# A change to a kernel

A Trainium2 kernel in Tile. Each change is traced through the code before it is run; then its result is given, and at the end why.

## The reference

~~~python
import jax, jax.numpy as jnp
from jax import lax
import numpy as np
D_MODEL = 2048
BATCH = 1
SEQ = 256
DEPTH = 1
HEAD_DIM = 128
N_FOX = 6
N_SB = 6
N_MEM = 4
N_MEM_TOK = 256
D_FF = 5632
CONV_W = 3
BLOCK_Q = 128
N_BRANCH = 3
EPS = 1e-6
FOX_W = N_FOX * HEAD_DIM
SB_W = N_SB * HEAD_DIM
MEM_W = N_MEM * HEAD_DIM
IN_COLS = 3 * FOX_W + N_FOX + 3 * SB_W + MEM_W + N_BRANCH * D_MODEL
kernel_name = 'fox_stickbreak_memory_gated_hybrid'
def rms_norm(t, g):
    tf = t.astype(jnp.float32)
    y = tf * lax.rsqrt(jnp.mean(tf * tf, axis=-1, keepdims=True) + EPS)
    return (y * g.astype(jnp.float32)).astype(t.dtype)
def split_heads(t, n):
    b, s, _ = t.shape
    return t.reshape(b, s, n, HEAD_DIM).transpose(0, 2, 1, 3)
def merge_heads(t):
    b, h, s, d = t.shape
    return t.transpose(0, 2, 1, 3).reshape(b, s, h * d)
def to_blocks(t):
    b, h, s = t.shape[:3]
    nb = s // BLOCK_Q
    t = t.reshape((b, h, nb, BLOCK_Q) + t.shape[3:])
    return jnp.moveaxis(t, 2, 0)
def from_blocks(t):
    nb, b, h, q, d = t.shape
    return jnp.moveaxis(t, 0, 2).reshape(b, h, nb * q, d)
def forgetting_attention(q, k, v, log_f):
    s_len = q.shape[2]
    scale = HEAD_DIM ** -0.5
    c = jnp.cumsum(log_f, axis=-1)
    key_pos = jnp.arange(s_len)
    def block(args):
        q_blk, c_blk, i = args
        q_pos = i * BLOCK_Q + jnp.arange(BLOCK_Q)
        s = jnp.einsum('bhqd,bhkd->bhqk', q_blk, k).astype(jnp.float32) * scale
        s = s + c_blk[..., :, None] - c[..., None, :]
        s = jnp.where(key_pos[None, :] <= q_pos[:, None], s, -jnp.inf)
        p = jax.nn.softmax(s, axis=-1)
        return jnp.einsum('bhqk,bhkd->bhqd', p.astype(v.dtype), v)
    nb = s_len // BLOCK_Q
    out = lax.map(block, (to_blocks(q), to_blocks(c), jnp.arange(nb)))
    return from_blocks(out)
def stick_breaking_attention(q, k, v):
    s_len = q.shape[2]
    scale = HEAD_DIM ** -0.5
    key_pos = jnp.arange(s_len)
    def block(args):
        q_blk, i = args
        q_pos = i * BLOCK_Q + jnp.arange(BLOCK_Q)
        z = jnp.einsum('bhqd,bhkd->bhqk', q_blk, k).astype(jnp.float32) * scale
        before = key_pos[None, :] < q_pos[:, None]
        log_beta = jax.nn.log_sigmoid(z)
        log_1m = jnp.where(before, log_beta - z, 0.0)
        log_remain = lax.cumsum(log_1m, axis=log_1m.ndim - 1, reverse=True) - log_1m
        a = jnp.where(before, jnp.exp(log_beta + log_remain), 0.0)
        return jnp.einsum('bhqk,bhkd->bhqd', a.astype(v.dtype), v)
    nb = s_len // BLOCK_Q
    out = lax.map(block, (to_blocks(q), jnp.arange(nb)))
    return from_blocks(out)
def memory_attention(q, k, v):
    s = jnp.einsum('bhqd,bhmd->bhqm', q, k).astype(jnp.float32) * (HEAD_DIM ** -0.5)
    p = jax.nn.softmax(s, axis=-1)
    return jnp.einsum('bhqm,bhmd->bhqd', p.astype(v.dtype), v)
def causal_depthwise_conv(u, w, b):
    c = u.shape[-1]
    y = lax.conv_general_dilated(u, w[:, None, :], window_strides=(1,),
                                 padding=[(CONV_W - 1, 0)],
                                 dimension_numbers=('NWC', 'WIO', 'NWC'),
                                 feature_group_count=c)
    return y + b
def setup_inputs(seed: int = 0) -> dict:
    key = jax.random.key(seed)
    ks = jax.random.split(key, 24)
    f32 = jnp.float32
    nrm = lambda k, shape, fan_in: jax.random.normal(k, shape, f32) * (fan_in ** -0.5)
    gain = lambda k, shape: 1.0 + 0.05 * jax.random.normal(k, shape, f32)
    x = jax.random.normal(ks[0], (BATCH, SEQ, D_MODEL), f32)
    mem = jax.random.normal(ks[1], (BATCH, N_MEM_TOK, D_MODEL), f32)
    b_forget = (jnp.linspace(1.0, 6.0, N_FOX, dtype=f32)[None, :]
                + 0.1 * jax.random.normal(ks[4], (DEPTH, N_FOX), f32))
    return {
        'x': x,
        'mem': mem,
        'g_mix': gain(ks[2], (DEPTH, D_MODEL)),
        'w_in': nrm(ks[3], (DEPTH, D_MODEL, IN_COLS), D_MODEL),
        'b_forget': b_forget,
        'g_q_fox': gain(ks[5], (DEPTH, HEAD_DIM)),
        'g_k_fox': gain(ks[6], (DEPTH, HEAD_DIM)),
        'g_mem': gain(ks[7], (DEPTH, D_MODEL)),
        'w_mem_kv': nrm(ks[8], (DEPTH, D_MODEL, 2 * MEM_W), D_MODEL),
        'g_q_mem': gain(ks[9], (DEPTH, HEAD_DIM)),
        'g_k_mem': gain(ks[10], (DEPTH, HEAD_DIM)),
        'w_br_fox': nrm(ks[11], (DEPTH, FOX_W, D_MODEL), FOX_W),
        'w_br_sb': nrm(ks[12], (DEPTH, SB_W, D_MODEL), SB_W),
        'w_br_mem': nrm(ks[13], (DEPTH, MEM_W, D_MODEL), MEM_W),
        'b_gate': 0.01 * jax.random.normal(ks[14], (DEPTH, N_BRANCH, D_MODEL), f32),
        'w_out': nrm(ks[15], (DEPTH, D_MODEL, D_MODEL), D_MODEL),
        'g_ffn': gain(ks[16], (DEPTH, D_MODEL)),
        'w_up': nrm(ks[17], (DEPTH, D_MODEL, 2 * D_FF), D_MODEL),
        'conv_w': nrm(ks[18], (DEPTH, CONV_W, 2 * D_FF), CONV_W),
        'conv_b': 0.01 * jax.random.normal(ks[19], (DEPTH, 2 * D_FF), f32),
        'w_down': nrm(ks[20], (DEPTH, D_FF, D_MODEL), D_FF),
    }
def reference(x, mem, g_mix, w_in, b_forget, g_q_fox, g_k_fox, g_mem, w_mem_kv,
              g_q_mem, g_k_mem, w_br_fox, w_br_sb, w_br_mem, b_gate, w_out,
              g_ffn, w_up, conv_w, conv_b, w_down):
    b, s, _ = x.shape
    cuts = np.cumsum([FOX_W, FOX_W, FOX_W, N_FOX, SB_W, SB_W, SB_W, MEM_W]).tolist()
    for l in range(DEPTH):
        h = rms_norm(x, g_mix[l])
        proj = h @ w_in[l]
        fq, fk, fv, f_logit, sq, sk, sv, mq, gates = jnp.split(proj, cuts, axis=-1)
        qa = rms_norm(split_heads(fq, N_FOX), g_q_fox[l])
        ka = rms_norm(split_heads(fk, N_FOX), g_k_fox[l])
        va = split_heads(fv, N_FOX)
        log_f = jax.nn.log_sigmoid(f_logit.astype(jnp.float32) + b_forget[l].astype(jnp.float32))
        o_fox = merge_heads(forgetting_attention(qa, ka, va, log_f.transpose(0, 2, 1)))
        o_sb = merge_heads(stick_breaking_attention(split_heads(sq, N_SB), split_heads(sk, N_SB),
                                                    split_heads(sv, N_SB)))
        mkv = rms_norm(mem, g_mem[l]) @ w_mem_kv[l]
        mk, mv = jnp.split(mkv, 2, axis=-1)
        qm = rms_norm(split_heads(mq, N_MEM), g_q_mem[l])
        km = rms_norm(split_heads(mk, N_MEM), g_k_mem[l])
        o_mem = merge_heads(memory_attention(qm, km, split_heads(mv, N_MEM)))
        g = jax.nn.sigmoid(gates.reshape(b, s, N_BRANCH, D_MODEL) + b_gate[l])
        merged = (g[:, :, 0] * (o_fox @ w_br_fox[l])
                  + g[:, :, 1] * (o_sb @ w_br_sb[l])
                  + g[:, :, 2] * (o_mem @ w_br_mem[l]))
        x = x + merged @ w_out[l]
        h2 = rms_norm(x, g_ffn[l])
        u = causal_depthwise_conv(h2 @ w_up[l], conv_w[l], conv_b[l])
        u_gate, u_val = jnp.split(u, 2, axis=-1)
        x = x + (jax.nn.silu(u_gate) * u_val) @ w_down[l]
    return x
_drawn_inputs = setup_inputs
def setup_inputs(seed=0):
    import zlib
    import numpy as np
    out = dict(_drawn_inputs(seed))
    spreads = {}
    factors = {'g_q_fox': 6.513,
     'g_k_fox': 7.273,
     'g_mem': 8.0,
     'g_q_mem': 8.0,
     'g_k_mem': 8.0,
     'b_gate': 8.0,
     'conv_b': 29.339,
     'g_ffn': 5.923}
    for name, (base, spread) in spreads.items():
        noise = np.random.default_rng([zlib.crc32(name.encode()), seed]).standard_normal(out[name].shape)
        drawn = base * np.exp(spread * noise) if base else spread * noise
        out[name] = __import__('jax').numpy.asarray(drawn.astype(out[name].dtype))
    for name, factor in factors.items():
        out[name] = (out[name] * factor).astype(out[name].dtype)
    return out
~~~

## The kernel

This version passes the check below. Parts that the changes do not touch are left out, as marked.

~~~python
from collections import deque
from contextlib import ExitStack
import concourse.bass as bass
import concourse.tile as tile
from concourse import mybir
from concourse.masks import make_identity
from concourse._compat import with_exitstack
F32 = mybir.dt.float32
F32R = mybir.dt.float32r
AF = mybir.ActivationFunctionType
ALU = mybir.AluOpType
AX = mybir.AxisListType
P = 128
S = 256
NT = S // P
D = 2048
KT = D // P
HD = 128
N_FOX, N_SB, N_MEM = 6, 6, 4
FOX_W, SB_W, MEM_W = N_FOX * HD, N_SB * HD, N_MEM * HD
D_FF = 5632
FT = D_FF // P
EPS = 1e-6
SCALE = HD ** -0.5
NEG = -3.0e38
C_LOGIT = 3 * FOX_W
C_SB = C_LOGIT + N_FOX
C_MQ = C_SB + 3 * SB_W
C_GATE = C_MQ + MEM_W
PIECE = 1024
WBUFS = 4
SBUFS = 4
BLOCKS = 14
WINDOW = 2
PLANS = ("eeeee" + "se" + "sse" + "ssse" + "sse" + "ss" + "eee", "e" + "ssse" * 4 + "sssee")
FORM_AHEAD = (13.0, 6.0, 3.0)
ALL_FOUR = {(0, p) for p in (2, 4, 5, 7, 9)} | {(1, p) for p in range(15) if p % 3}
AHEAD = 2
GATE_PLANS = (("e" * 8, "essessee", "essessee"), ("eeesssee", "essessee", "essessee"))
GATE_SEVENS = 4
EARLY = (
    (0, 1, 1), (0, 1, 3), (0, 2, 1), (0, 2, 3), (1, 0, 1), (1, 0, 2), (1, 1, 1), (1, 1, 3), (1, 2, 1), (1, 2, 3),
    (0, 3, 1), (0, 3, 2), (1, 3, 0), (1, 3, 1), (1, 3, 2),
)
EARLY_AT = (4, 9, 14, 20, 26, 32, 38, 50, 56, 62, 68, 74, 80, 92, 94)
OUT_PLANS = ("eeesssee", "eessseee")
OUT_SEVENS = 3
NSEVEN = tuple(plan.count("s") for plan in PLANS)
# ... lines 49 to 74 left out
):
    nc = tc.nc
    nc.scalar.preload_act_table_set("natural_log_exp_and_others")
    cst = ctx.enter_context(tc.tile_pool(name="cst", bufs=1))
    wp = ctx.enter_context(tc.tile_pool(name="wp", bufs=WBUFS))
    xt_pool = ctx.enter_context(tc.tile_pool(name="xt_pool", bufs=1))
    sm = ctx.enter_context(tc.tile_pool(name="sm", bufs=4))
    idle = cst.tile([P, 384], mybir.dt.bfloat16, name="idle")
    nc.vector.memset(idle, 0.0)
    sm_pad = sm.tile([P, 160], F32, tag="pad", bufs=1, name="sm_pad")
    nc.gpsimd.memset(sm_pad, 0.0)
    ppx = ctx.enter_context(ExitStack())
    pp = ppx.enter_context(tc.tile_pool(name="pp", bufs=8, space=bass.MemoryType.PSUM))
    xrs = ctx.enter_context(ExitStack())
    xrp = xrs.enter_context(tc.tile_pool(name="xrp", bufs=1, side="right", reuse_waits="tile"))
    dram = ctx.enter_context(tc.tile_pool(name="dram", bufs=1, space=bass.MemoryType.DRAM))
    pp2 = []
    def bank(name):
        if pp2:
            return two_banks(name)[:, 0]
        return pp.tile([P, 512], F32, tag="bank", name=name)
    spare = bank("spare")
    def keep_busy(n):
        for _ in range(n):
            tc.keep_in_program_order(
                nc.tensor.matmul(spare[:, :384], lhsT=idle[:, :P], rhs=idle, start=True, stop=True)
            )
    waiting, active, window = deque(), [], [WINDOW]
    def later(gen):
        waiting.append(gen)
    def tick():
        if not pinned[0]:
            more_sums()
        while waiting and len(active) < window[0]:
            active.append([waiting.popleft(), 0])
        for a in list(active):
            if a[1] > 0:
                a[1] -= 1
                continue
            try:
                a[1] = next(a[0]) or 0
            except StopIteration:
                active.remove(a)
    issued = set()
    extras, early, since = [], list(EARLY), [0]
    def more_sums():
        since[0] += 1
        if since[0] in EARLY_AT:
            extras.append([early_sum(*early.pop(0)), 0])
        for a in list(extras):
            if a[1] > 0:
                a[1] -= 1
                continue
            try:
                a[1] = next(a[0]) or 0
            except StopIteration:
                extras.remove(a)
    def until(*names):
        while not issued.issuperset(names):
            yield
    def finish():
        while waiting or active:
            tick()
    pinned, in_order = [True], [False]
    def pin(ins):
        if pinned[0]:
            tc.keep_in_program_order(ins)
    def piece(src, a, n, name):
        raw = wp.tile([P, PIECE], F32, tag="raw", name=f"raw_{name}")
        hi = wp.tile([P, PIECE], F32R, tag="hi", bufs=SBUFS, name=f"hi_{name}")
        lo = wp.tile([P, PIECE], F32R, tag="lo", bufs=SBUFS, name=f"lo_{name}")
# ... lines 146 to 155 left out
    def passes(o, xk, t, wh, wl, first, last):
        xh = xk[:, t * P : (t + 1) * P]
        xl = xk[:, S + t * P : S + (t + 1) * P]
        nc.tensor.matmul(o, lhsT=xh, rhs=wh, start=first, stop=False)
        nc.tensor.matmul(o, lhsT=xl, rhs=wh, start=False, stop=False)
        nc.tensor.matmul(o, lhsT=xh, rhs=wl, start=False, stop=last)
    def product(x_of, w, nk, n0, n, name):
        ps = [bank(f"{name}_{t}") for t in range(NT)]
        wv = w.rearrange("(k p) n -> p k n", p=P)
        for k in range(0, nk, 2):
            a = min(2, nk - k)
            wh, wl = piece(wv[:, k : k + a, n0 : n0 + n], a, n, f"{name}_{k}")
            order = [(j, t) for j in range(a) for t in range(NT)]
            if k + a == nk:
# ... lines 170 to 174 left out
    def split_to(dst, src):
        nc.scalar.copy(dst[:, :S], src)
        nc.vector.tensor_tensor(dst[:, S:], src, dst[:, :S].bitcast(F32), ALU.subtract)
# ... lines 178 to 202 left out
    ident = cst.tile([P, P], F32, name="ident")
    make_identity(nc, ident)
    xres = xrp.tile([P, NT, D], F32, name="xres")
    xv = x[0].rearrange("(t p) d -> p t d", p=P)
    mv = mem[0].rearrange("(t p) d -> p t d", p=P)
    memres = xt_pool.tile([P, NT, D], F32, tag="xt", name="memres")
    def load_rows(q, srcs, name):
        n = sum(r for _, r in srcs)
        rows = cst.tile([n, P], F32, name=f"rows_{name}")
        at_row = 0
        for src, r in srcs:
            q.dma_start(rows[at_row : at_row + r, :], src)
            at_row += r
        return rows
    def to_columns(rows, dst, name):
        n = rows.shape[0]
        ps = bank(f"cols_{name}")
        nc.tensor.transpose(ps[:, :n], rows, ident[:n, :n])
        pin(nc.vector.tensor_copy(dst, ps[:, :n]))
    tiles_of = lambda g: g.rearrange("(k p) -> k p", p=P)
    def mem_piece(k):
        pin(nc.sync.dma_start(memres[:, :, k * P : (k + 2) * P], mv[:, :, k * P : (k + 2) * P]))
    rows_mem = load_rows(nc.scalar, [(tiles_of(g_mem[0]), KT)], "mem")
    mem_piece(0)
    bfor = cst.tile([P, N_FOX], F32, name="bfor")
    ones = cst.tile([P, P], F32, name="ones")
    nc.gpsimd.memset(ones, 1.0)
    upto = cst.tile([P, P], F32, name="upto")
# ... lines 231 to 233 left out
    after = cst.tile([P, P], F32, name="after")
    nc.gpsimd.affine_select(
        after, ones, pattern=[[-1, P]], compare_op=ALU.is_gt, fill=0.0, base=0, channel_multiplier=1
    )
    qscale = cst.tile([P, 1], F32, name="qscale")
    nc.vector.memset(qscale, SCALE)
    keep_busy(7)
    gmem_c = cst.tile([P, KT], F32, name="gmem_c")
    to_columns(rows_mem, gmem_c, "mem")
    gmix_c = cst.tile([P, 2 * KT + 4], F32, name="gmix_c")
# ... lines 244 to 246 left out
    gh = cst.tile([P, 4], F32, name="gh")
    taps = cst.tile([P, 4, 2 * FT], F32, name="taps")
# ... lines 249 to 267 left out
    def rsqrt_mean(dst, ss, n, count, name):
        a = sm.tile([P, 16], F32, tag="nwa", name=f"nwa_{name}")
        t = sm.tile([P, 16], F32, tag="nwt", name=f"nwt_{name}")
        y = sm.tile([P, 16], F32, tag="nwy", name=f"nwy_{name}")
        a, t, y = a[:, :n], t[:, :n], y[:, :n]
        nc.vector.tensor_scalar(a, ss, 1.0 / count, EPS, ALU.mult, ALU.add)
        nc.scalar.activation(t, a, AF.Ln)
        nc.scalar.activation(y, t, AF.Exp, scale=-0.5)
        nc.vector.tensor_tensor(t, y, y, ALU.mult)
        nc.vector.scalar_tensor_tensor(t, t, -0.5, a, ALU.mult, ALU.mult)
        nc.vector.scalar_tensor_tensor(dst, t, 1.5, y, ALU.add, ALU.mult)
    def square_part(ss, src, n, name):
        for t in range(NT):
            junk = sm.tile([P, 512], F32, tag="junk", bufs=2, name=f"junk_{name}_{t}_{n}")
            tc.keep_in_program_order(
                nc.scalar.activation(
                    junk, src[:, t, n * 512 : (n + 1) * 512], AF.Square, accum_out=ss[:, t, n : n + 1]
                )
            )
    def row_rstd(dst, ss, name):
        tot = sm.tile([P, NT], F32, tag="tot", name=f"tot_{name}")
        nc.vector.tensor_reduce(tot, ss, AX.X, ALU.add)
        rsqrt_mean(dst, tot, NT, D, name)
    rstd = cst.tile([P, NT], F32, name="rstd")
    rstd_m = cst.tile([P, NT], F32, name="rstd_m")
    rstd_f = cst.tile([P, NT], F32, name="rstd_f")
    ssm = cst.tile([P, NT, 4], F32, name="ssm")
    ssx = cst.tile([P, NT, 4], F32, name="ssx")
    ssf = cst.tile([P, NT, 4], F32, name="ssf")
    mix = ctx.enter_context(ExitStack())
    op = mix.enter_context(tc.tile_pool(name="op", bufs=1))
    bp = mix.enter_context(tc.tile_pool(name="bp", bufs=BLOCKS))
    gp = mix.enter_context(tc.tile_pool(name="gp", bufs=4))
    def block(name, dt=F32):
        return bp.tile([P, 1024], dt, tag="blk", name=name)
# ... lines 303 to 305 left out
    def early_sum(nn, b, p):
# ... lines 307 to 315 left out
        add = lambda o, i: nc.vector.tensor_tensor(o, o, i, ALU.add)
# ... lines 317 to 321 left out
        sums_of[nn, b, p] = [dram.tile([P, PIECE], F32, name=f"T{j}_{name}") for j in range(2)]
# ... lines 323 to 327 left out
    def heads_of(b):
        return b.rearrange("p (h s) -> p h s", h=4)
    def rows_of(b):
        return b.rearrange("p (t n) -> p t n", t=NT)
    def plain_heads(ps, rs, name):
        y = rows_of(block(f"y_{name}"))
        for t in range(NT):
            nc.scalar.activation(y[:, t], ps[t], AF.Copy, scale=rs[:, t : t + 1])
        return y
    def norm_heads(ps, rs, name):
        y = plain_heads(ps, rs, name)
        ss = sm.tile([P, NT * 4], F32, tag="hss", name=f"hss_{name}")
        for t in range(NT):
            sq = sm.tile([P, 512], F32, tag="junk", bufs=2, name=f"sq_{name}_{t}")
# ... lines 342 to 345 left out
        r = sm.tile([P, NT * 4], F32, tag="hr", name=f"hr_{name}")
# ... lines 347 to 371 left out
    memT = op.tile([P, KT, 2 * S], F32R, tag="ot", name="memT")
    def x_piece(k):
        pin(nc.sync.dma_start(xres[:, :, k * P : (k + 2) * P], xv[:, :, k * P : (k + 2) * P]))
    def x_squares():
        for j in range(4):
            square_part(ssx, xres, j, "x")
            yield
        row_rstd(rstd, ssx, "x")
    kv = [[bank(f"kv_{c}_{t}") for t in range(NT)] for c in range(2)]
    kvw = w_mem_kv[0].rearrange("(k p) n -> p k n", p=P)
    def kv_part(k, c, wh, wl):
        for t in range(NT):
            passes(kv[c][t], memT[:, k], t, wh, wl, k == 0, k == KT - 1)
    kvp = {}
    def kv_half(k, c):
        wh, wl = piece(kvw[:, k : k + 1, c * 512 : (c + 1) * 512], 1, 512, f"kv{k}_{c}")
        kvp[k, c] = wh[:, 0], wl[:, 0]
    def kv_whole(k):
        wh, wl = piece(kvw[:, k : k + 1, :], 1, 1024, f"kv{k}")
        for c in range(2):
            cols = slice(c * 512, (c + 1) * 512)
            kvp[k, c] = wh[:, 0, cols], wl[:, 0, cols]
# ... lines 394 to 398 left out
    for k in range(KT):
# ... lines 400 to 419 left out
        if k == 9:
            row_rstd(rstd_m, ssm, "m")
            xT = xt_pool.tile([P, KT, 2 * S], F32R, tag="xt", name="xT")
# ... lines 423 to 437 left out
    oT = op.tile([P, N_FOX + N_SB + N_MEM, 2 * S], F32R, tag="ot", name="oT")
    def softmax_rows(dst, src, name):
        nm = sm.tile([P, 1], F32, tag="nm", name=f"nm_{name}")
        nc.vector.tensor_reduce(nm, src, AX.X, ALU.max, negate=True)
        rs = sm.tile([P, 1], F32, tag="rs", name=f"rs_{name}")
        nc.scalar.activation(dst, src, AF.Exp, bias=nm, accum_out=rs)
        nc.vector.reciprocal(rs, rs)
        nc.vector.tensor_scalar(dst, dst, rs, None, ALU.mult)
    def weighted(pT, v, h, oh, o):
        c = slice((h % 4) * HD, (h % 4 + 1) * HD)
        vh = v[h // 4]
        nc.tensor.matmul(o[:, :S], lhsT=vh[:, 0, c], rhs=pT[:, :S], start=True, stop=False)
        nc.tensor.matmul(o[:, P:S], lhsT=vh[:, 1, c], rhs=pT[:, S : S + P], start=False, stop=True)
        split_to(oT[:, oh, :], o[:, :S])
    ps = proj(C_MQ, MEM_W, "mq")
    finish()
    keep = tc.keep_in_program_order
    xrs.close()
    gx = ctx.enter_context(ExitStack())
    gxp = gx.enter_context(tc.tile_pool(name="gx", bufs=1, side="right", reuse_waits="tile"))
    rbc = cst.tile([P, S], F32, name="rbc")
    nrstd = cst.tile([P, NT], F32, name="nrstd")
    FS3, FS1, FS2, FS4 = range(4)
    xf = [gxp.tile([P, 4, 2, P], F32R, name=f"xf{p}") for p in range(GATE_SEVENS)]
    def x_forms(p):
        flat = xT[:, 2 * p : 2 * p + 3].rearrange("p k s -> p (k s)").bitcast(F32)
        v = flat[:, :1024].rearrange("p (k l t q) -> p k l t q", k=2, l=2, t=NT)
        d = sm.tile([P, 512], F32, tag="junk", bufs=2, name=f"xd_{p}").rearrange("p (f l q) -> p f l q", f=2, l=2)
# ... lines 466 to 524 left out
    fl = cst.tile([P, NT, N_FOX], F32, name="fl")
# ... lines 526 to 530 left out
    lf = cst.tile([P, NT, N_FOX], F32, name="lf")
    ab = cst.tile([P, NT, N_FOX], F32, name="ab")
    cq = cst.tile([P, NT, N_FOX], F32, name="cq")
# ... lines 534 to 537 left out
    def running_sums():
        yield 2
        cps = bank("cps")
        nc.tensor.matmul(cps[:, :N_FOX], lhsT=upto, rhs=lf[:, 0], start=True, stop=True)
        nc.tensor.matmul(cps[:, 8 : 8 + N_FOX], lhsT=ones, rhs=lf[:, 0], start=True, stop=False)
        nc.tensor.matmul(cps[:, 8 : 8 + N_FOX], lhsT=upto, rhs=lf[:, 1], start=False, stop=True)
        nc.vector.tensor_copy(cq[:, 0], cps[:, :N_FOX])
        nc.vector.tensor_copy(cq[:, 1], cps[:, 8 : 8 + N_FOX])
        issued.add("sums")
    def fox_head(h):
# ... lines 548 to 556 left out
        A = bank(f"fa_{h}")
        B = bank(f"fb_{h}")
# ... lines 559 to 591 left out
    def diagonal(a):
        for c in (0, S):
            nc.gpsimd.affine_select(
                a[:, c : c + P], a[:, c : c + P], pattern=[[1, P]], compare_op=ALU.is_gt,
                fill=0.0, base=0, channel_multiplier=-1,
            )
    def sb_head(h):
# ... lines 599 to 602 left out
        Z = bank(f"z_{h}")
# ... lines 604 to 651 left out
    def load_1k(src, name):
        at = ring[0][turns[0] % len(ring[0])]
        turns[0] += 1
        if at == "w":
            raw = wp.tile([P, PIECE], F32, tag="raw", name=name)
        else:
            raw = block(name)
        keep(nc.sync.dma_start(raw[:, : src.shape[1]], src))
        return raw
    def halves(src, name):
        n = src.shape[1]
        hi = wp.tile([P, PIECE], F32R, tag="hi", bufs=SBUFS, name=f"hi_{name}")
        lo = wp.tile([P, PIECE], F32R, tag="lo", bufs=SBUFS, name=f"lo_{name}")
        pin(nc.scalar.copy(hi[:, :n], src))
        pin(nc.vector.tensor_tensor(lo[:, :n], src, hi[:, :n].bitcast(F32), ALU.subtract))
        return [(hi[:, i : i + 512], lo[:, i : i + 512]) for i in range(0, n, 512)]
    def triple(o, a, w, first=False, last=False):
        nc.tensor.matmul(o, lhsT=a[0], rhs=w[0], start=first, stop=False)
        nc.tensor.matmul(o, lhsT=a[1], rhs=w[0], start=False, stop=False)
        nc.tensor.matmul(o, lhsT=a[0], rhs=w[1], start=False, stop=last)
    def x_of(k, t):
        return xT[:, k, t * P : (t + 1) * P], xT[:, k, S + t * P : S + (t + 1) * P]
    def xf_of(p, f):
        return xf[p][:, f, 0], xf[p][:, f, 1]
    def by_eight(p, src, X, name, first, last, A):
        w = {}
        def make(k):
            def prep():
                w[k] = halves(load_1k(src(k), f"raw_{name}_{k}"), f"{name}_{k}")
            return prep
        def use(k):
            def run():
                if first and k == 2 * p:
                    X.extend(bank(f"{name}_x{i}") for i in range(4))
                for t in range(NT):
                    for n in range(2):
                        triple(X[2 * t + n], A(k, t), w[k][n], first and k == 2 * p)
            return run
        def close():
            for t in range(NT):
                for n in range(2):
                    for k in (2 * p, 2 * p + 1):
                        triple(X[2 * t + n], A(k, t), w[k][n], last=k == 2 * p + 1)
        k0, k1 = 2 * p, 2 * p + 1
        return [(make(k0), (lambda: None) if last else use(k0)), (make(k1), close if last else use(k1))]
    def by_seven(p, src, X, Y, name, first, last, A, F, sums=None):
        k0, k1 = 2 * p, 2 * p + 1
        w, raw = {}, {}
        add = lambda o, i: keep(nc.vector.tensor_tensor(o, o, i, ALU.add))
        def p0():
            raw[0] = load_1k(src(k0)[:, :512] if sums else src(k0), f"raw_{name}_{k0}")
            (w["00"],) = halves(raw[0][:, :512], f"{name}_{k0}")
        def p1():
            raw[1] = load_1k(src(k1), f"raw_{name}_{k1}")
            w["10"], w["11"] = halves(raw[1], f"{name}_{k1}")
            if sums:
                for j in range(2):
                    raw[j] = load_1k(sums[j], f"raw_{name}_{p}t{j}")
                return
            add(raw[0][:, :512], raw[0][:, 512:])
            add(raw[0][:, 512:], raw[1][:, 512:])
            add(raw[1][:, 512:], raw[0][:, :512])
            add(raw[1][:, :512], raw[1][:, 512:])
        def p2():
            w["T1"], w["T3"] = halves(raw[0], f"{name}_{p}t13")
        def p3():
            w["T4"], w["T2"] = halves(raw[1], f"{name}_{p}t42")
        def u0():
            if first:
                Y.extend(bank(f"{name}_y{i}") for i in range(4))
            triple(Y[0], A(k0, 0), w["00"], first, last)
        def u1():
            triple(X[0], A(k1, 0), w["10"])
            triple(X[1], F(p, FS4), w["11"])
        def u2():
            triple(Y[2], F(p, FS1), w["T1"], first, last)
            triple(Y[3], F(p, FS3), w["T3"], first, last)
        def u3():
            triple(Y[1], F(p, FS2), w["T2"], first, last)
            triple(X[2], A(k1, 1), w["T4"])
        return [(p0, u0), (p1, u1), (p2, u2), (p3, u3)]
    gates = {}
    todo_at, g_steps = {}, []
    def behind(n, do):
        todo_at.setdefault(n, []).append(do)
    def gate_block(nn, b, plan, alone):
# ... lines 738 to 746 left out
        def bias():
            for n in range(2):
                n0 = nn * PIECE + n * 512
                bg = gp.tile([P, 512], F32, tag="bg", name=f"bg_{name}_{n}")
                keep(nc.sync.dma_start(bg, b_gate[0, b, n0 : n0 + 512].partition_broadcast(P)))
                bgs.append(bg)
        def gather():
            gs.extend(rows_of(block(f"{name}_{n}")) for n in range(2))
            e, f = (sm.tile([P, 512], F32, tag="junk", bufs=2, name=f"{c}_{name}") for c in "ef")
# ... lines 756 to 766 left out
        def evict():
            if not ns:
                gs.extend(rows_of(block(f"{name}_{n}")) for n in range(2))
            for t in range(NT):
                for n in range(2):
                    stt(gs[n][:, t], X[2 * t + n], rs(t), gs[n][:, t] if ns else bgs[n], ALU.add)
            gates[nn, b] = gs
        def curve(n):
            g = gates[nn, b][n]
            pin(nc.scalar.activation(g, g, AF.Sigmoid))
# ... lines 777 to 792 left out
    def run_gates():
        for prep, _ in g_steps[:AHEAD]:
            prep()
        for i, (_, use) in enumerate(g_steps):
            if i + AHEAD < len(g_steps):
                g_steps[i + AHEAD][0]()
            use()
            for f in todo_at.pop(i, []):
                f()
            tick()
        assert not todo_at
        g_steps.clear()
    def first_pin():
        pinned[0] = True
    def more_raws():
        ring[0], turns[0] = "wbwbwbw", 0
# ... lines 809 to 846 left out
    for nn in range(2):
# ... lines 848 to 854 left out
        if nn == 1:
            gx.close()
            xrs2 = ctx.enter_context(ExitStack())
            xrp2 = xrs2.enter_context(tc.tile_pool(name="xrp2", bufs=1, side="right", reuse_waits="tile"))
            xres = xrp2.tile([P, NT, D], F32, name="xagain")
            again = [slice(n * 512, (n + 1) * 512) for n in range(4)]
        for n in range(2 * nn, 2 * nn + 2):
# ... lines 862 to 864 left out
            for i, (w, k0, nk, b) in enumerate(branches):
# ... lines 866 to 871 left out
                for t in range(NT):
# ... lines 873 to 875 left out
                    else:
                        nc.vector.tensor_tensor(g[:, t], g[:, t], ps[t], ALU.mult)
                        nc.vector.tensor_tensor(acc[:, t], acc[:, t], g[:, t], ALU.add)
            later(merged_T(acc, n) if n % 2 == 0 else merged_fixed(acc, n))
    hT = xt_pool.tile([P, KT, 2 * S], F32R, tag="xt", name="hT")
    rb = sm.tile([P, 512], F32, tag="junk", bufs=2, name="rb")[:, :S].rearrange("p (t s) -> p t s", t=NT)
# ... lines 882 to 897 left out
    xkeep = [dram.tile([P, NT, 512], F32, name=f"xkeep{n}") for n in range(4)]
    def m_of(k, t):
        a = mT[k // 2][:, k % 2]
        return a[:, t * P : (t + 1) * P], a[:, S + t * P : S + (t + 1) * P]
    def mf_of(p, f):
        return mf[p][:, f, 0], mf[p][:, f, 1]
    def out_block(nn, plan):
        name = f"o{nn}"
        src = lambda k: wv_out[:, k, nn * PIECE : (nn + 1) * PIECE]
        X, Y = [], []
        s, ns = 0, plan.count("s")
        straight = list(range(ns, KT // 2))
        xr = lambda t, n: xres[:, t, nn * PIECE + n * 512 : nn * PIECE + (n + 1) * 512]
        tt = lambda o, a, b, op=ALU.add: keep(nc.vector.tensor_tensor(o, a, b, op))
        e, f = [], []
        def part(j):
            if j == 0:
                e.append(sm.tile([P, 512], F32, tag="junk", bufs=2, name=f"e_{name}"))
                f.append(sm.tile([P, 512], F32, tag="junk", bufs=2, name=f"f_{name}"))
# ... lines 917 to 919 left out
            elif j == 1:
                tt(f[0], e[0], Y[2])
                tt(e[0], e[0], Y[3])
                tt(xr(0, 1), xr(0, 1), f[0], ALU.subtract)
            else:
                tt(xr(1, 0), xr(1, 0), e[0])
                tt(e[0], e[0], Y[2])
                tt(xr(1, 1), xr(1, 1), e[0], ALU.subtract)
        def results():
            for n in range(2):
                for t in range(NT):
                    tt(xr(t, n), xr(t, n), X[2 * t + n])
            for n in range(2 * nn, 2 * nn + 2):
                nc.gpsimd.dma_start(xkeep[n], xres[:, :, n * 512 : (n + 1) * 512])
                later(hidden_T(n))
        for i, c in enumerate(plan):
            if c == "s":
                g_steps.extend(by_seven(s, src, X, Y, name, s == 0, s == ns - 1, m_of, mf_of, sums_of.get((nn, 3, s))))
                s += 1
                if s == ns:
                    for j in range(3):
                        behind(len(g_steps) - 1 + j, lambda j=j: part(j))
            else:
                g_steps.extend(by_eight(straight.pop(0), src, X, name, i == 0, i == len(plan) - 1, m_of))
        assert not straight
        behind(len(g_steps) - 1 if nn else len(g_steps), results)
    ring[0], turns[0] = "wbwbwbw", 0
    assert not early and not extras
    for nn in range(2):
        out_block(nn, OUT_PLANS[nn])
# ... lines 950 to 955 left out
    pp2.append(pp2x.enter_context(tc.tile_pool(name="pp2", bufs=4, space=bass.MemoryType.PSUM, reuse_waits="tile")))
    def two_banks(name):
        return pp2[0].tile([P, 2, 512], F32, tag="pair", name=name)
    ff = ctx.enter_context(tc.tile_pool(name="ff", bufs=1, reuse_waits="tile"))
    aT = ff.tile([P, FT, 2 * S], F32R, name="aT")
# ... lines 961 to 965 left out
    def conv_pool():
        assert not waiting and not active
        xrs2.close()
        sp = side.enter_context(tc.tile_pool(name="sp", bufs=2, reuse_waits="tile"))
        cp = uv.enter_context(tc.tile_pool(name="cp", bufs=4, side="right", reuse_waits="tile"))
        us = [cp.tile([P, 2, S + 2], F32, bufs=1, name=f"u{i}") for i in range(2)]
        for u in us:
            nc.vector.memset(u[:, :, 0:2], 0.0)
        cps.extend((cp, us, sp))
    def scratch(name):
        return sm.tile([P, 512], F32, tag="junk", bufs=2, name=name).rearrange("p (i s) -> p i s", i=2)
    def conv(ps, f, s):
        cp, us, _ = cps
        u = us[f // 2 % 2]
        taps_of = lambda j, i: taps[:, j, s * FT + f + i : s * FT + f + i + 1]
        tail = f >= FT - 4 and s == 1
        cr = scratch(f"cr_{f}_{s}")
        nc.scalar.copy(cr, ps[:, :, S:])
# ... lines 984 to 987 left out
        y = cp.tile([P, 2, S], F32, tag="y", name=f"y_{f}_{s}")
# ... lines 989 to 997 left out
        if s == 0:
            nc.scalar.activation(y, y, AF.Silu)
            ys[f] = y
        else:
            g = ys.pop(f)
            nc.vector.tensor_tensor(g, g, y, ALU.mult)
            if tail:
# ... lines 1005 to 1008 left out
                yield
            nc.vector.tensor_tensor(a[:, :, S:], g, a[:, :, :S].bitcast(F32), ALU.subtract)
            ended.append(f)
    ended = []
    made = {}
    asked = [(0, p) for p in range(NSEVEN[0])] + [(1, p) for p in range(NSEVEN[1])]
    def weight_sums(nb, p):
        n0 = nb * PIECE
        r = [
            cps[2].tile([P, 2, 512], F32, tag=f"r{j}", bufs=1 + j, name=f"r{j}_{nb}_{p}") for j in range(2)
        ]
        for j, n in ((1, 1), (1, 0), (0, 1), (0, 0)):
            tc.keep_in_program_order(
                nc.sync.dma_start(r[j][:, n], dv[:, 2 * p + j, n0 + n * 512 : n0 + (n + 1) * 512])
            )
            yield 1
        yield 1
        add = lambda o, i: tc.keep_in_program_order(nc.vector.tensor_tensor(o, o, i, ALU.add))
        four = (nb, p) in ALL_FOUR
        add(r[0][:, 0], r[0][:, 1])
        if four:
            add(r[0][:, 1], r[1][:, 1])
        yield 1
        add(r[1][:, 1], r[0][:, 0])
        add(r[1][:, 0], r[1][:, 1])
        made[nb, p] = [dram.tile([P, PIECE], F32, name=f"T{j}_{nb}_{p}") for j in range(1 + four)]
        if four:
            nc.gpsimd.dma_start(made[nb, p][1], r[0].rearrange("p b n -> p (b n)"))
        yield 1
        nc.gpsimd.dma_start(made[nb, p][0], r[1].rearrange("p b n -> p (b n)"))
    FS3, FS1, FS2, FS4 = range(4)
    kept = {}
    to_form = list(range(max(NSEVEN)))
    def early_forms(p):
        keep = tc.keep_in_program_order
        flat = aT[:, 2 * p : 2 * p + 3].rearrange("p k s -> p (k s)").bitcast(F32)
        v = flat[:, :1024].rearrange("p (k l t q) -> p k l t q", k=2, l=2, t=NT)
        whole = cps[2].tile([P, 512], F32, tag="fr", bufs=1, name=f"fr_{p}")
        r = whole.rearrange("p (f q) -> p f q", f=4)
        d = whole.rearrange("p (l f q) -> p f l q", l=2, f=2)
        two = flat[:, : 2 * 640].rearrange("p (a b) -> p a b", b=640)[:, :, :512]
        two = two.rearrange("p a (l t q) -> p a l t q", l=2, t=NT)[:, :, :, 0]
        tt = nc.vector.tensor_tensor
        keep(tt(d, two, v[:, 0, :, 1].unsqueeze(1).to_broadcast([P, 2, 2, P]), ALU.subtract))
        keep(tt(r[:, :2], r[:, :2], r[:, 2:], ALU.add))
        yield 1
        keep(tt(r[:, 2:], v[:, :, 0, 0], v[:, :, 1, 0], ALU.add))
        keep(nc.vector.scalar_tensor_tensor(r[:, FS2], r[:, FS1], -1.0, r[:, FS2], ALU.mult, ALU.subtract))
        keep(tt(r[:, FS4], r[:, FS2], r[:, FS4], ALU.add))
        kept[p] = dram.tile([P, 512], F32, name=f"F_{p}")
        yield 1
        nc.gpsimd.dma_start(kept[p], whole)
    adding, n_ticks = [], [0]
    def add_on():
        for a in list(adding):
            if a[1] > 1:
                a[1] -= 1
                continue
            try:
                a[1] = next(a[0])
            except StopIteration:
                adding.remove(a)
    for f0 in range(0, FT, 4):
        for s in range(2):
            pairs = [two_banks(f"u{f0 + i}_{s}") for i in (0, 2)]
            c0 = s * D_FF + f0 * P
            for k in range(0, KT, 2):
                hi, lo = piece(upv[:, k : k + 2, c0 : c0 + 512], 2, 512, f"u{f0}_{s}_{k}")
                for j in range(2):
                    first, last = k + j == 0, k + j == KT - 1
                    for i, part in ((0, hi), (1, hi), (0, lo), (1, lo), (2, hi), (3, hi), (2, lo), (3, lo)):
                        ps = pairs[i // 2][:, i % 2]
                        c = slice(i * P, (i + 1) * P)
                        if part is hi:
                            nc.tensor.matmul(ps, lhsT=hi[:, j, c], rhs=hT[:, k + j, :], start=first, stop=False)
                        else:
                            nc.tensor.matmul(ps[:, :S], lhsT=lo[:, j, c], rhs=hT[:, k + j, :S], start=False, stop=last)
                n_ticks[0] += 1
                if asked and n_ticks[0] > 8 and n_ticks[0] % 6 == 2:
                    adding.append([weight_sums(*asked.pop(0)), 0])
                if to_form and n_ticks[0] % 8 == 5 and 2 * to_form[0] in ended:
                    adding.append([early_forms(to_form.pop(0)), 0])
                add_on()
                tick()
            if not cps:
                conv_pool()
            for i in (0, 2):
                later(conv(pairs[i // 2], f0 + i, s))
    assert not asked and not to_form
    while adding:
        add_on()
    dn = []
    def down_pool():
        if not dn:
            assert len(cps) == 3 and len(ended) == FT // 2
            uv.close()
            side.close()
            dn.append(ctx.enter_context(tc.tile_pool(name="dn", bufs=4, side="right", reuse_waits="tile")))
        return dn[0]
    keep = tc.keep_in_program_order
    ov = out[0].rearrange("(t p) d -> p t d", p=P)
    sf = xt_pool.tile([P, KT * 512], F32R, tag="xt", name="sf")
    def pieces_at(p):
        return aT[:, 2 * p : 2 * p + 2]
    def pieces_of(p):
        return pieces_at(p).rearrange("p k (l t q) -> p k l t q", l=2, t=NT)
    def form_of(p, f):
        if f == FS4:
            return pieces_of(p)[:, 0, :, 1]
        if p < 10:
            return sf[:, :7680].rearrange("p (a f l q) -> p a f l q", a=10, f=3, l=2)[:, p, f]
        return pieces_at(31 - p).rearrange("p k (f l q) -> p (k f) l q", f=2, l=2)[:, f]
    slots = {0: sf[:, 7680:].bitcast(F32)}
    def form_slot(p):
        if p % 2 not in slots:
            slots[1] = down_pool().tile([P, 512], F32, tag="fr", bufs=1, name="fr")
        return slots[p % 2]
    def forms(p):
        to, last = form_of(p, slice(0, 3)), form_of(p, FS4)
        row = lambda: form_slot(p).rearrange("p (f q) -> p f q", f=4)
        def take():
            nc.gpsimd.dma_start(form_slot(p), kept[p])
        def high():
            r = row()
            keep(nc.scalar.copy(to[:, :, 0], r[:, :3]))
            keep(nc.scalar.copy(last[:, 0], r[:, FS4]))
        def low():
            r, tt = row(), nc.vector.tensor_tensor
            keep(tt(to[:, :, 1], r[:, :3], to[:, :, 0].bitcast(F32), ALU.subtract))
            keep(tt(last[:, 1], r[:, FS4], last[:, 0].bitcast(F32), ALU.subtract))
        return take, high, low
    turn = [0]
    def buffer(name):
        turn[0] += 1
        if turn[0] > 10 and turn[0] % 3 == 0:
            return down_pool().tile([P, PIECE], F32, tag="more", bufs=2, name=name)
        return wp.tile([P, PIECE], F32, tag="raw", name=name)
    def load(src, name):
        raw = buffer(f"raw_{name}")
        keep(nc.sync.dma_start(raw[:, : src.shape[1]], src))
        return raw
    def parts(src, name):
        n = src.shape[1]
        hi = wp.tile([P, PIECE], F32R, tag="hi", bufs=SBUFS, name=f"hi_{name}")
        lo = wp.tile([P, PIECE], F32R, tag="lo", bufs=SBUFS, name=f"lo_{name}")
        keep(nc.scalar.copy(hi[:, :n], src))
        keep(nc.vector.tensor_tensor(lo[:, :n], src, hi[:, :n].bitcast(F32), ALU.subtract))
        return [(hi[:, i : i + 512], lo[:, i : i + 512]) for i in range(0, n, 512)]
    def three(o, ah, al, w, first=False, last=False):
        nc.tensor.matmul(o, lhsT=ah, rhs=w[0], start=first, stop=False)
        nc.tensor.matmul(o, lhsT=al, rhs=w[0], start=False, stop=False)
        nc.tensor.matmul(o, lhsT=ah, rhs=w[1], start=False, stop=last)
    def a_of(k, t):
        a = aT[:, k]
        return a[:, t * P : (t + 1) * P], a[:, S + t * P : S + (t + 1) * P]
    def f_of(p, f):
        to = form_of(p, f)
        return to[:, 0], to[:, 1]
    steps = []
    def eight(p, n0, X, first, last):
        w = {}
        def make(k):
            def prep():
                w[k] = parts(load(dv[:, k, n0 : n0 + PIECE], f"d{n0}_{k}"), f"d{n0}_{k}")
            return prep
        def use(k):
            def run():
                for t in range(NT):
                    for n in range(2):
                        three(X()[t][n], *a_of(k, t), w[k][n], first and k == 2 * p)
            return run
        def close():
            for t in range(NT):
                for n in range(2):
                    for k in (2 * p, 2 * p + 1):
                        three(X()[t][n], *a_of(k, t), w[k][n], last=k == 2 * p + 1)
        k0, k1 = 2 * p, 2 * p + 1
        steps.append((make(k0), (lambda: None) if last else use(k0)))
        steps.append((make(k1), close if last else use(k1)))
    def seven(p, n0, X, Y, first, last):
        k0, k1 = 2 * p, 2 * p + 1
        name = f"{n0}_{p}"
        w, raw = {}, {}
        four = (n0 // PIECE, p) in ALL_FOUR
        def p0():
            n = 512 if four else PIECE
            raw[0] = load(dv[:, k0, n0 : n0 + n], f"s{n0}_{k0}")
            (w["00"],) = parts(raw[0][:, :512], f"s{n0}_{k0}")
        def p1():
            raw[1] = load(dv[:, k1, n0 : n0 + PIECE], f"s{n0}_{k1}")
            w["10"], w["11"] = parts(raw[1], f"s{n0}_{k1}")
        def p2():
            raw[2] = load(made[n0 // PIECE, p][0], f"t{name}")
            raw[3] = down_pool().tile([P, PIECE], F32, tag="t13", bufs=2, name=f"t13_{name}")
            if four:
                keep(nc.sync.dma_start(raw[3], made[n0 // PIECE, p][1]))
            else:
                keep(nc.vector.tensor_tensor(raw[3][:, :512], raw[0][:, :512], raw[0][:, 512:], ALU.add))
                keep(nc.vector.tensor_tensor(raw[3][:, 512:], raw[0][:, 512:], raw[1][:, 512:], ALU.add))
            w["T4"], w["T2"] = parts(raw[2], f"t42_{name}")
        def p3():
            w["T1"], w["T3"] = parts(raw[3], f"t13_{name}")
        def u0():
            three(Y()[0], *a_of(k0, 0), w["00"], first, last)
        def u1():
            three(X()[0][0], *a_of(k1, 0), w["10"])
            three(X()[0][1], *f_of(p, FS4), w["11"])
        def u2():
            three(Y()[1], *f_of(p, FS2), w["T2"], first, last)
            three(X()[1][0], *a_of(k1, 1), w["T4"])
        def u3():
            three(Y()[2], *f_of(p, FS1), w["T1"], first, last)
            three(Y()[3], *f_of(p, FS3), w["T3"], first, last)
        steps.extend(((p0, u0), (p1, u1), (p2, u2), (p3, u3)))
    xrows = {}
    def residual(nb):
        for t in range(NT):
            for n in range(2):
                xrows[nb, t, n] = down_pool().tile([P, 512], F32, tag="xr", name=f"xr_{nb}_{t}_{n}")
                nc.gpsimd.dma_start(xrows[nb, t, n], xkeep[2 * nb + n][:, t])
    def gather(nb, Y):
        yield 2
        xr = lambda t, n: xrows[nb, t, n]
        e, f = (sm.tile([P, 512], F32, tag="junk", bufs=2, name=f"{c}_{nb}") for c in "ef")
# ... lines 1233 to 1245 left out
    def start(nb):
        if nb == 0:
            pairs = [two_banks(f"d{nb}_{i}") for i in range(4)]
            b = [pair[:, i] for pair in pairs for i in range(2)]
        else:
            pp2x.close()
            pp3 = ctx.enter_context(tc.tile_pool(name="pp3", bufs=8, space=bass.MemoryType.PSUM, reuse_waits="tile"))
            b = [pp3.tile([P, 512], F32, tag="bank", name=f"d{nb}_{i}") for i in range(8)]
            for i in (4, 5, 6):
                keep(nc.vector.memset(b[i][:, :1], 0.0))
        banks[nb] = [[b[2 * t + n] for n in range(2)] for t in range(NT)], b[4:]
    def results(nb):
        for t in range(NT):
            for n in range(2):
                parts_ = 2 if (nb, t, n) == (1, 1, 1) else 1
                for i in range(parts_):
                    w = 512 // parts_
                    oc = slice(i * w, (i + 1) * w)
                    xc = slice(nb * PIECE + n * 512 + i * w, nb * PIECE + n * 512 + (i + 1) * w)
                    xr = xrows[nb, t, n][:, oc]
                    keep(nc.vector.tensor_tensor(xr, xr, banks[nb][0][t][n][:, oc], ALU.add))
                    (nc.scalar if nb else nc.gpsimd).dma_start(ov[:, t, xc], xr)
    after_step, begin, times = {}, {}, []
    def at(n, do):
        after_step.setdefault(n, []).append(do)
    for nb, plan in enumerate(PLANS):
        n0 = nb * PIECE
        ns, s = plan.count("s"), 0
        X, Y = (lambda nb=nb: banks[nb][0]), (lambda nb=nb: banks[nb][1])
        straight = list(range(FT // 2 - 1, ns - 1, -1)) if nb else list(range(ns, FT // 2))
        n_done = 0
        if nb == 0:
            at(-1, lambda: start(0))
        for i, c in enumerate(plan):
            if c == "s":
                begin.setdefault(s, sum(times))
                seven(s, n0, X, Y, s == 0, s == ns - 1)
                s += 1
                if s == ns:
                    at(len(steps) - 1, lambda nb=nb: later(gather(nb, banks[nb][1])))
            else:
                eight(straight.pop(0), n0, X, i == 0, i == len(plan) - 1)
                n_done += 1
                if n_done == 4:
                    at(len(steps) - 1, lambda nb=nb: residual(nb))
            times.extend([1.19] * 4 if c == "s" else [2.72] * 2)
        assert s == ns and not straight
        at(len(steps) - 1, finish)
        at(len(steps) - 1, lambda nb=nb: results(nb))
        if nb == 0:
            at(len(steps) - 1, lambda: start(1))
    for p in sorted(begin):
        for do, ahead in zip(forms(p), FORM_AHEAD):
            sum_t, n = 0.0, 0
            while sum_t + times[n] <= begin[p] - ahead:
                sum_t += times[n]
                n += 1
            at(max(n - 1, 6 if p == 1 else 0), do)
    window[0] = 4
    for f in after_step.pop(-1):
        f()
    for prep, _ in steps[:AHEAD]:
        prep()
    for i, (_, use) in enumerate(steps):
        if i + AHEAD < len(steps):
            steps[i + AHEAD][0]()
        use()
        todo = after_step.pop(i, [])
        for f in todo:
            f()
        tick()
    finish()
_INS = [
# ... lines 1319 to 1321 left out
_OUTS = [((1, 256, 2048), 'float32')]
def kernel(**inputs):
# ... lines 1324 to 1330 left out
    for name in _INS:
        a = _np.ascontiguousarray(inputs[name])
        arrays[f"in_{name}_dram"] = a
        args.append(nc.dram_tensor(f"in_{name}_dram", a.shape, _mybir.dt.from_np(a.dtype), kind="ExternalInput").ap())
    for i, (shape, dtype) in enumerate(_OUTS):
        dt = _mybir.dt.from_np(_np.dtype(dtype))
        args.append(nc.dram_tensor(f"out_{i}_dram", shape, dt, kind="ExternalOutput").ap())
# ... lines 1338 to 1343 left out
~~~

## The check

Each version is built for the chip and then run in the instruction-level simulator with its race detector on. The run must end, and the outputs must be finite and agree with the reference within bounds. A version can fail by a data race, a semaphore race, a deadlock, NaN or inf, wrong values, a read of memory that it has not written, or a refusal by the build. The simulator fills memory that was never written with NaN and refuses most reads of bytes that still belong to an earlier tile. Tile gives a tile its slot at its first write; tiles of one tag take their slots in the order in which the code first writes them, while other ready work may be reordered; a deadlock over slots is found when the kernel is built.

## Change 1, to the kernel above

~~~diff
--- before.py
+++ after.py
@@ -32,9 +32,11 @@
 SBUFS = 4
 BLOCKS = 14
 WINDOW = 2
-PLANS = ("eeeee" + "se" + "sse" + "ssse" + "sse" + "ss" + "eee", "e" + "ssse" * 4 + "sssee")
+PLANS = ("eeeee" + "sse" * 2 + "ssse" + "sse" + "s" + "eee", "e" + "ssse" * 4 + "sssee")
+FORM_AT = (4, 5, 6)
 FORM_AHEAD = (13.0, 6.0, 3.0)
-ALL_FOUR = {(0, p) for p in (2, 4, 5, 7, 9)} | {(1, p) for p in range(15) if p % 3}
+ALL_FOUR = {(0, p) for p in (1, 3, 5, 6, 8)} | {(1, p) for p in range(14) if p % 3}
+HERE = {(0, 9)}
 AHEAD = 2
 GATE_PLANS = (("e" * 8, "essessee", "essessee"), ("eeesssee", "essessee", "essessee"))
 GATE_SEVENS = 4
@@ -1012,6 +1014,7 @@
     ended = []
     made = {}
     asked = [(0, p) for p in range(NSEVEN[0])] + [(1, p) for p in range(NSEVEN[1])]
+    asked = [a for a in asked if a not in HERE]
     def weight_sums(nb, p):
         n0 = nb * PIECE
         r = [
@@ -1058,7 +1061,7 @@
         kept[p] = dram.tile([P, 512], F32, name=f"F_{p}")
         yield 1
         nc.gpsimd.dma_start(kept[p], whole)
-    adding, n_ticks = [], [0]
+    adding, n_ticks, n_form = [], [0], [0]
     def add_on():
         for a in list(adding):
             if a[1] > 1:
@@ -1084,10 +1087,12 @@
                         else:
                             nc.tensor.matmul(ps[:, :S], lhsT=lo[:, j, c], rhs=hT[:, k + j, :S], start=False, stop=last)
                 n_ticks[0] += 1
-                if asked and n_ticks[0] > 8 and n_ticks[0] % 6 == 2:
+                if asked and n_ticks[0] > 8 and n_ticks[0] % 7 == 2:
                     adding.append([weight_sums(*asked.pop(0)), 0])
-                if to_form and n_ticks[0] % 8 == 5 and 2 * to_form[0] in ended:
-                    adding.append([early_forms(to_form.pop(0)), 0])
+                if to_form and n_ticks[0] >= n_form[0] and n_ticks[0] % 8 in FORM_AT and 1 < n_ticks[0] % 7 < 6:
+                    if 2 * to_form[0] in ended:
+                        adding.append([early_forms(to_form.pop(0)), 0])
+                        n_form[0] = n_ticks[0] + 6
                 add_on()
                 tick()
             if not cps:
@@ -1197,6 +1202,17 @@
         def p1():
             raw[1] = load(dv[:, k1, n0 : n0 + PIECE], f"s{n0}_{k1}")
             w["10"], w["11"] = parts(raw[1], f"s{n0}_{k1}")
+        def q1():
+            p1()
+            for c in (0, 512):
+                o, i = raw[0][:, c : c + 512], raw[c // 512][:, 512:]
+                keep(nc.vector.tensor_tensor(o, o, i, ALU.add))
+        def q2():
+            w["T1"], w["T3"] = parts(raw[0], f"t13_{name}")
+            for o, i in ((raw[1][:, 512:], raw[0][:, :512]), (raw[1][:, :512], raw[1][:, 512:])):
+                keep(nc.vector.tensor_tensor(o, o, i, ALU.add))
+        def q3():
+            w["T4"], w["T2"] = parts(raw[1], f"t42_{name}")
         def p2():
             raw[2] = load(made[n0 // PIECE, p][0], f"t{name}")
             raw[3] = down_pool().tile([P, PIECE], F32, tag="t13", bufs=2, name=f"t13_{name}")
@@ -1219,7 +1235,10 @@
         def u3():
             three(Y()[2], *f_of(p, FS1), w["T1"], first, last)
             three(Y()[3], *f_of(p, FS3), w["T3"], first, last)
-        steps.extend(((p0, u0), (p1, u1), (p2, u2), (p3, u3)))
+        if (n0 // PIECE, p) in HERE:
+            steps.extend(((p0, u0), (q1, u1), (q2, u3), (q3, u2)))
+        else:
+            steps.extend(((p0, u0), (p1, u1), (p2, u2), (p3, u3)))
     xrows = {}
     def residual(nb):
         for t in range(NT):
@@ -1295,7 +1314,7 @@
         if nb == 0:
             at(len(steps) - 1, lambda: start(1))
     for p in sorted(begin):
-        for do, ahead in zip(forms(p), FORM_AHEAD):
+        for do, ahead in zip(forms(p), (22.0, 13.0, 10.5) if p == 13 else FORM_AHEAD):
             sum_t, n = 0.0, 0
             while sum_t + times[n] <= begin[p] - ahead:
                 sum_t += times[n]
~~~

### Trace

1. The hunks, in order.
 - `PLANS[0]` becomes `"eeeee" + "sse" * 2 + "ssse" + "sse" + "s" + "eee"`. `FORM_AT` and `HERE = {(0, 9)}` are new. `ALL_FOUR` gets new members for block 0 and loses (1, 14).
 - `asked` drops (0, 9), so that pair gets no `made` DRAM tile.
 - `n_form` is added. `weight_sums` starts at `n_ticks % 7 == 2` and the rule for `early_forms` is new (tags r0, r1, fr).
 - `seven` gains `q1`, `q2`, `q3`, which work in place on `raw[0]` and `raw[1]`, for pairs in `HERE`.
 - The loop that places `forms(p)` uses `(22.0, 13.0, 10.5)` for p = 13. It touches `slots[1]`, `kept[13]` and `form_of(13)`.

2. Counts in the plans. New plan 0 has 2+2+3+2+1 = 10 `s` and 5+1+1+1+1+3 = 12 `e`; 22 equals `FT // 2`. Plan 1 has 15 `s` and 7 `e`. `assert s == ns and not straight` holds, and `NSEVEN` stays (10, 15).

3. Do all the weight sums get started? `asked` has 25 - 1 = 24 entries. There are 11 * 2 * 8 = 176 ticks. The starts are 9, 16, ..., 170, which is 24. The last generator takes eight calls, up to tick 177, and `while adding: add_on()` drains the rest. At tick 9 `cps` exists, since `conv_pool()` runs after tick 8. Within one generator r0 is first written at offset 2 and last read at offset 6; the next generator writes r0 at offset 9. The r0 turnover stays in order.

4. Do all 15 early forms get started? Ticks with `n % 8` in 4..6, `n % 7` in 2..5 and spacing 6 or more are, from 30: 30, 37, 44, 52, 60, 68, 86, 93, 100, 108, 116, 124, 142, 149, 156, 164, 172, which is 17. Form p needs `2 * p in ended`; its conv is queued at tick 16 * (p // 2 + 1). Form 2 at 44 follows 32 by 12 ticks, form 4 at 60 follows 48 by 12, and form 14 at 156 follows 128 by 28. Two slots are spare. Part of `conv` is left out, so its exact length is not known.

5. The in-place pair (0, 9). It is not in `ALL_FOUR`, so `p0` loads 1024 columns. `q1` calls `p1`, then makes raw0 low += raw0 high, and raw0 high += raw1 high. `q2` splits raw0 into T1, T3, then raw1 high += raw0 low, raw1 low += raw1 high. `q3` splits raw1 into T4, T2. That is the chain of adds in `by_seven`. w["10"] and w["11"] are split before raw1 is altered, and Tile keeps write after read. The steps run `(q2, u3), (q3, u2)`: u3 needs T1, T3 and u2 needs T2, T4, each ready. `made[0, 9]` is never read. All operands are fp32 SBUF tensors on VectorE, which is legal.

6. (1, 14) outside `ALL_FOUR`: `p0` then loads 1024 columns, `made[1, 14]` has one tile, and `p2` takes the `else` branch with raw0 high present. This is consistent.

7. When is `down_pool()` first called? Times: five `e` end at 27.20, so begin[1] = 27.20 + 4.76 = 31.96. Take for p = 1 aims at 18.96; six steps of 2.72 end at 16.32 and a seventh at 19.04, so n = 6 and `max(5, 6)` gives step 6. It was step 7 before. Six ticks have run by then, and `assert ... len(ended) == FT // 2` must hold. The `conv` lines that decide it are partly left out, so this stays open. The explicit floor of 6 in the code is the only printed figure.

8. The shared form slots. `form_slot(p)` returns `slots[p % 2]`: one buffer for all even p, and one for all odd p, created once. `take` overwrites it, and `high` and `low` read it. Tile follows the order in which the code writes these accesses. So `low` of p has to be traced before `take` of p + 2. Is that so for every p?

9. Plan 0 begins: p0 27.20, p1 31.96, p2 42.16, p3 46.92, p4 57.12, p5 61.88, p6 66.64, p7 76.84, p8 81.60, p9 91.80; end 112.88. Low at minus 3, take at minus 13.
 - p0 low 24.20, p2 take 29.16; p1 28.96, p3 33.92; p2 39.16, p4 44.12; p3 43.92, p5 48.88. All in order.
 - p4 low 54.12, p6 take 53.64: step 28 ends at 54.40, so both fall on step 27, and `sorted(begin)` appends the low first. In order.
 - p5 58.88, p7 63.84; p6 63.64, p8 68.60; p7 73.84, p9 78.80. In order.

10. Plan 1 starts at step 64, time 112.88. First `e` to 118.32; each `ssse` is 14.28 + 5.44 = 19.72. p9 runs again at 118.32 + 3 * 19.72 = 177.48 (step 108). Begins: p10 182.24, p11 187.00, p12 197.20, p13 201.96, p14 206.72.
 - p10 low 179.24, p12 take 184.20: in order. p12 low 194.20, p14 take 193.72: steps 120 and 121 end at 194.48 and 197.20, so both fall on step 119, low first.
 - p13 take is now 201.96 - 22 = 179.96. p11 high aims at 181.00 and p11 low at 184.00.

11. Quantised: steps 108 to 113 end at 178.67, 179.86, 181.05, 182.24, 183.43, 184.62. For 179.96, n = 110, so p13 take is at step 109. For 181.00, n = 110, so p11 high is also at step 109, registered earlier. For 184.00, n = 113, so p11 low is at step 112. The margins are 0.05 or more, far above float rounding.

12. The traced order is thus p11 high, p13 take, p11 low. The DMA `nc.gpsimd.dma_start(form_slot(p), kept[p])` replaces slot 1 with form 13. Then `tt(to[:, :, 1], r[:, :3], to[:, :, 0]..., ALU.subtract)` computes form 13 minus the high half of form 11. Does a fresh tile rescue it? No: `if p % 2 not in slots` creates slot 1 once only.

13. Consequence: `f_of(11)` gives high + low close to form 13. It feeds FS1 to FS4 of pair 11 in block 1 (steps 116 to 119), against pair 11's weights. All values are finite and written. Tile orders high before the DMA and the DMA before low, so no race arises. The error is the size of a whole pair's product in columns 1024 to 2047, not a rounding residue.

14. The target of p13's earlier high: `pieces_at(18)` is last used by the `e` at steps 106, 107, ending at 177.48; high at 188.96 comes later. No second fault there.

15. Weighing: the `down_pool` assertion at step 6 is possible but undecided by the printed lines. The overwrite of form 11 before its `low` follows with certainty from printed numbers. The forecast is a run that ends with finite but wrong values.

Verdict before the run: it gives wrong values (chance of passing: 4 in 100).

### Result

The version gave wrong values.

~~~text
output 0 (1, 256, 2048): relative error 2.493e-01 (under 2e-2 is asked for); farthest at (0, 235, 1164): 57.71443176269531 for -14.498401641845703
~~~

## Trying a fix

Steps 10 to 13 found it: take of p = 13 at step 109 refills slot 1 before low of p = 11 at step 112. Output 0's 2.493e-01 and its farthest column, 1164, in block 1, fit. Take needs a lead below 17.96; high and low may stay early.

~~~diff
--- before.py
+++ after.py
@@ -1315,5 +1315,5 @@
             at(len(steps) - 1, lambda: start(1))
     for p in sorted(begin):
-        for do, ahead in zip(forms(p), (22.0, 13.0, 10.5) if p == 13 else FORM_AHEAD):
+        for do, ahead in zip(forms(p), (17.0, 13.0, 10.5) if p == 13 else FORM_AHEAD):
             sum_t, n = 0.0, 0
             while sum_t + times[n] <= begin[p] - ahead:
~~~

Take of p = 13 now aims at 184.96; step 113 ends at 184.62, so it lands there, after low of p = 11 at step 112. Its high follows at step 116 and its low at step 118, before use at 201.96. No tile or count changes. The run already passed the build and the pool assertion. A smaller second error hidden under the first one is the remaining risk. Chance of passing: 94 in 100.

The patched version passed the check.

The run confirms that moving the `take` of p = 13 behind the `low` of p = 11 cures the fault; the patched version was not run on a chip. "Take needs a lead below 17.96" is too strict: leads up to 18.53 still land on step 112, appended after that `low`. The patch gives up five units of pair 13's load lead. The placement loop still enforces no such order: the `low` of p = 4 and the `take` of p = 6 share step 27, the `low` of p = 12 and the `take` of p = 14 share step 119, and both cases rest on append order.

## Why change 1 failed

The rule comes from the code: a slot picked by `slots[p % 2]` may be refilled only after the previous same-parity `low` in the traced order. Tile keeps the order as written and does not mend it, so a chip would compute the same wrong sums. Before the change the uniform `FORM_AHEAD` protected these lines: it put pair 13's `take` on step 116.

The trace in hindsight. The forecast was right, and steps 8 to 12 decided it. Recounting the begins, the step ends, the 24 sum starts and the 17 form ticks gives the same figures. Step 7 left open whether `len(ended) == FT // 2` holds at step 6, since `conv` is partly left out; the run reached its outputs, so that assertion held. Step 4 also rested on `conv`; the closing assertion on `to_form` held too. In the patched version the other hunks of the change stand as they were, and the check passes.

To carry over. When a change gives one item a longer lead for loading a buffer that is reused by parity, place that load and the previous same-parity item's last read on the step grid, including order within a step, and check that the load comes after.
